# A change to a kernel

A Trainium2 kernel in Tile. Each change is traced through the code before it is run; then its result is given, and at the end why.

## The inputs

From the reference program:

~~~python
D_MODEL = 1024
BATCH = 1
SEQ = 512
DEPTH = 2
CHUNK = 64
QBLOCK = 128
N_A = DEPTH // 2
N_B = DEPTH - N_A
FOX_HEADS = 16
FOX_HEAD_DIM = 64
FOX_WIDTH = FOX_HEADS * FOX_HEAD_DIM
MLA_HEADS = 16
MLA_NOPE = 128
MLA_ROPE = 64
MLA_V = 128
KV_LORA = 256
Q_LORA = 768
ROPE_THETA = 10000.0
D_FF = 2816
CONV_W = 3
EPS = 1e-6
N_EVEN = (DEPTH + 1) // 2
N_ODD = DEPTH // 2
NSA_HEADS = 8
HEAD_DIM = 64
KV_GROUPS = 2
HEADS_PER_GROUP = NSA_HEADS // KV_GROUPS
N_BRANCH = 3
CMP_BLOCK = 32
CMP_STRIDE = 16
CMP_HIDDEN = 128
SEL_BLOCK = 64
SEL_TOPK = 8
WINDOW = 512
Q_BLOCK = 128
FORCE_BONUS = 1e4
NEG = -1e30
POOL_WIDTH = D_MODEL // 2
POOL_WINDOWS = (2, 4, 8, 16)
POOL_GROUPS = len(POOL_WINDOWS)
POOL_GROUP_DIM = POOL_WIDTH // POOL_GROUPS
NSA_WIDTH = NSA_HEADS * HEAD_DIM
KV_WIDTH = KV_GROUPS * HEAD_DIM
GATE_WIDTH = NSA_HEADS * N_BRANCH
IN_WIDTH = NSA_WIDTH + N_BRANCH * 2 * KV_WIDTH + GATE_WIDTH + POOL_WIDTH
MIX_WIDTH = NSA_WIDTH + POOL_WIDTH
CONV_WIDTH = 31
def setup_inputs(seed=0):
    out = dict(first_inputs(seed))
    for name, value in second_inputs(seed + 1).items():
        if name != "x":
            out[name + "_2"] = value
    return out
def setup_inputs(seed=0):
    import zlib
    import numpy as np
    out = dict(_drawn_inputs(seed))
    spreads = {}
    factors = {'fox_norm': 8.0,
     'kv_in_norm': 8.0,
     'kv_norm': 8.0,
     'mla_norm': 8.0,
     'q_norm': 8.0,
     'ffn_norm': 4.072,
     'ffn_conv_b': 8.0,
     'cmp_pos_k_2': 22.455,
     'conv_b_pw1_2': 5.916,
     'conv_b_dw_2': 3.107,
     'conv_ln_b_2': 6.224,
     'conv_b_pw2_2': 3.853}
    for name, (base, spread) in spreads.items():
        noise = np.random.default_rng([zlib.crc32(name.encode()), seed]).standard_normal(out[name].shape)
        drawn = base * np.exp(spread * noise) if base else spread * noise
        out[name] = __import__('jax').numpy.asarray(drawn.astype(out[name].dtype))
    for name, factor in factors.items():
        out[name] = (out[name] * factor).astype(out[name].dtype)
    return out
~~~

## The kernel

This version passes the check below. Parts that the changes do not touch are left out, as marked.

~~~python
from contextlib import ExitStack
import numpy as np
import concourse.bass as bass
import concourse.tile as tile
from concourse import mybir
from concourse._compat import with_exitstack
F32 = mybir.dt.float32
F32R = mybir.dt.float32r
AF = mybir.ActivationFunctionType
OP = mybir.AluOpType
AX = mybir.AxisListType
PSUM = bass.MemoryType.PSUM
P = 128
T = 512
D = 1024
NC8 = D // P
NQ = T // P
FF = 2816
HF = FF // P
RAW = 1024
NEGM = -1e30
EPS = 1e-6
_INS = [
# ... lines 24 to 30 left out
_VECS = {}
def _blocks(w, col_sets):
    k = w.shape[0] // P
    r = w.reshape(k, P, w.shape[1])
    return np.ascontiguousarray(
        np.stack([r[:, :, c].transpose(1, 0, 2).reshape(P, -1) for c in col_sets])
    )
def _cols(*starts, n=P):
    return np.concatenate([np.arange(s, s + n) for s in starts])
def _pad_rows(a, rows=P):
    out = np.zeros((rows, a.shape[1]), a.dtype)
    out[: a.shape[0]] = a
    return out
def _lay_out(i):
    g = {n: np.asarray(i[n]) for n in _INS}
    o = {}
    o["xt"] = np.ascontiguousarray(g["x"][0].T.reshape(NC8, P, T).transpose(1, 0, 2).reshape(P, -1))
    vec = []
    at = 0
    def add(name, a):
        nonlocal at
        _VECS[name] = (at, a.shape[1])
        at += a.shape[1]
        vec.append(_pad_rows(a))
    def fm(v):
        return v.reshape(-1, P).T
    add("fox_norm", fm(g["fox_norm"][0]))
    add("kv_in", fm(g["kv_in_norm"]))
# ... lines 59 to 83 left out
    def per_tile(w):
        return _blocks(w, [_cols(m * P) for m in range(w.shape[1] // P)])
    def pairs(w, half):
        return _blocks(w, [_cols(j * P + s) for j in range(half // P) for s in (0, half)])
    w = g["w_fox_in"][0]
    o["fox_qk"] = pairs(w[:, : 2 * D], D)
# ... lines 90 to 133 left out
    o["mix_p"] = np.concatenate([_blocks(mo[512 + h * 256 : 768 + h * 256], [_cols(b * T, n=T) for b in range(2)]) for h in range(2)])
    o["pw1"] = pairs(g["conv_w_pw1_2"][0], D)
    o["pw2"] = per_tile(g["conv_w_pw2_2"][0])
    q = np.arange(P)[:, None]
    c = np.arange(T)[None, :] - 384
    f = np.float32
    o["c_ident"] = np.eye(P, dtype=f)
    o["c_causal"] = np.where(c <= q, 0.0, NEGM).astype(f)
    o["c_chunk"] = np.where(c < (q // 64 + 1) * 64, 0.0, NEGM).astype(f)
    o["c_alibi"] = np.stack(
        [np.where(c <= q, f(2.0 ** -(h + 1)) * (c - q).astype(f), NEGM).astype(f) for h in range(8)]
    )
    inv = f(10000.0) ** (-np.arange(0, 64, 2, dtype=f) / f(64))
    ang = (np.arange(T, dtype=f)[:, None] * inv[None, :]).astype(f)
    cs, sn = np.cos(ang).T, np.sin(ang).T
    o["c_rope"] = np.ascontiguousarray(
        np.concatenate([np.tile(cs, (4, 1)), np.concatenate([-sn, sn, -sn, sn])], axis=1).astype(f)
    )
    n = np.arange(32)[None, None, :]
    t = (np.arange(NQ)[None, :, None] * P + np.arange(P)[:, None, None])
    dist = t - (n * 16 + 31)
    ok = (dist >= 0) & (n < 31)
    o["c_cmp"] = np.concatenate(
        [np.where(ok, -dist.astype(f), 256.0 * NEGM).reshape(P, -1), (t[:, :, 0] >= 31).astype(f)], axis=1
    ).astype(f)
    o["c_inv"] = np.tile(
        np.concatenate([1.0 / np.minimum(np.arange(16) + 1.0, wd) for wd in (2, 4, 8, 16)])[None], (P, 1)
    ).astype(f)
    return o
PRIO_DMA = 300
PRIO_W = 100
FOX_NS = 2100.0
MLA_NS = 4000.0
NSA_NS = 900.0
def NORM(V, G):
    return G
CONV_V = 0.65
CONV_ON = [(0, "g"), (1, "v"), (2, "g"), (3, "v"), (4, "g"), (5, "v"), (6, "p"), (7, "p")]
EDGE = 1.0
class _Fill:
    def __init__(self, due=0.0):
        self.q = []
        self.due = 0.0
        self.left = due
    def push(self, name, gen, at=None):
        self.q.insert(len(self.q) if at is None else at, (name, gen))
    def run(self, ns):
        self.due += ns
        while self.q and self.due > 0:
            try:
                step = next(self.q[0][1])
                self.due -= step
                self.left -= step
            except StopIteration:
                self.q.pop(0)
        if not self.q:
            self.due = 0.0
    def share(self, part):
        self.run(max(self.left, 0.0) * part)
    def _all(self, gen):
        for step in gen:
            self.left -= step
    def need(self, name):
        while any(n == name for n, _ in self.q):
            self._all(self.q.pop(0)[1])
    def drain(self):
        while self.q:
            self._all(self.q.pop(0)[1])
@with_exitstack
def _body(ctx, tc, a, out, stop=None):
    nc = tc.nc
    V, S, G, PE = nc.vector, nc.scalar, nc.gpsimd, nc.tensor
    cp = ctx.enter_context(tc.tile_pool(name="cp", bufs=1))
    wp = ctx.enter_context(tc.tile_pool(name="wp", bufs=3))
    xp = ctx.enter_context(tc.tile_pool(name="xp", bufs=1))
    tp = ctx.enter_context(tc.tile_pool(name="tp", bufs=1))
    ps = ctx.enter_context(tc.tile_pool(name="ps", bufs=8, space=PSUM))
    def phase(name):
        return tc.tile_pool(name=name, bufs=1, reuse_waits="tile")
    def bank(name="acc"):
        return ps.tile([P, T], F32, tag="ps", name=name)
    nvec = a["vecs"].shape[1]
    vecs = cp.tile([P, nvec], F32, name="vecs")
    x = xp.tile([P, NC8, T], F32, name="x")
    xs = [xp.tile([P, NC8, T], F32R, name="xs" + s) for s in "hl"]
    ident = cp.tile([P, P], F32, name="ident")
    nc.sync.dma_start(vecs[:, :NC8], a["vecs"][:, :NC8])
    def load_x():
        for c in range(NC8):
            nc.sync.dma_start(x[:, c], a["xt"][:, c * T : (c + 1) * T])
            if c == 1:
                yield
        nc.sync.dma_start(ident, a["c_ident"])
        nc.sync.dma_start(vecs[:, NC8:], a["vecs"][:, NC8:])
        yield
    ones = cp.tile([P, P], F32, name="ones")
    G.memset(ones, 1.0)
    mhalf = cp.tile([P, NQ], F32, name="mhalf")
    G.memset(mhalf, -0.5)
    def vec(name, j, rows=P):
        o = _VECS[name][0] + j
        return vecs[:rows, o : o + 1]
    def bc(t):
        return t.bitcast(F32)
    def split(hi, lo, src, scale=None):
        if scale is None:
            S.copy(hi, src)
            V.tensor_sub(lo, src, bc(hi))
        else:
            S.activation(hi, src, AF.Copy, scale=scale)
            V.scalar_tensor_tensor(lo, src, scale, bc(hi), op0=OP.mult, op1=OP.subtract)
    def load(src, k):
        n = src.shape[-1]
        with tc.high_priority(offset=PRIO_DMA):
            raw = wp.tile([P, RAW], F32, tag="raw", name="raw", bufs=3)
            nc.sync.dma_start(raw[:, :n], src)
        with tc.high_priority(offset=PRIO_W):
            hi = wp.tile([P, RAW], F32R, tag="hi", name="hi")
            lo = wp.tile([P, RAW], F32R, tag="lo", name="lo")
            split(hi[:, :n], lo[:, :n], raw[:, :n])
        return [z[:, :n].rearrange("p (k c) -> p k c", k=k) for z in (hi, lo)]
    def mm3(acc, lh, ll, rh, rl, first, last):
        PE.matmul(acc, lh, rh, start=first, stop=False)
        PE.matmul(acc, lh, rl, start=False, stop=False)
        PE.matmul(acc, ll, rh, start=False, stop=last)
    STEP = 3 * 216.0
    def lin(acc, w, act, ks, cols, first=True, last=True, w0=0):
        wh, wl = w
        ah, al = act
        for n, k in enumerate(ks):
            mm3(acc, wh[:, k - w0, cols], wl[:, k - w0, cols], ah[:, k], al[:, k],
                first and n == 0, last and n == len(ks) - 1)
            yield STEP
    def go(gen):
        for _ in gen:
            pass
    def sl(m, n=P):
        return slice(m * n, (m + 1) * n)
    class Stats:
        def __init__(self):
            self.s = None
        def add(self, src, on=None, scale=1.0):
            sq = tp.tile([P, T], F32, name="sq", tag="sq", bufs=3)
            if on is None:
                S.activation(sq, src, AF.Square, scale=scale)
            else:
                on.tensor_mul(sq, src, src)
            if self.s is None:
                self.s = tp.tile([P, T], F32, name="ssum", tag="sq", bufs=3)
                G.tensor_copy(self.s, sq)
            else:
                G.tensor_add(self.s, self.s, sq)
        def sums(self):
            pt = bank("pst")
            for i in range(NQ):
                PE.matmul(pt[:, i : i + 1], self.s[:, sl(i)], ones[:, 0:1], start=True, stop=True)
            return pt[:, :NQ]
    def rsqrt(dst, src, n, eps):
        v = tp.tile([P, NQ], F32, name="var", tag="var", bufs=2)
        V.tensor_scalar(v, src, 1.0 / n, eps, op0=OP.mult, op1=OP.add)
        G.tensor_tensor(dst, v, mhalf, op=OP.pow)
    def spread(r, pool, name):
        dg = tp.tile([P, T], F32, name="dg", tag="sq", bufs=3)
        for i in range(NQ):
            V.tensor_scalar(dg[:, sl(i)], ident, r[:, i : i + 1], None, op0=OP.mult)
        pr = bank("pr")
        PE.matmul(pr, ones, dg, start=True, stop=True)
        rb = pool.tile([P, T], F32, name=name, tag=name)
        S.copy(rb, pr)
        return rb
    class Norm:
        def __init__(self, st, n, pool, name, tiles=2):
            self.st, self.n, self.pool, self.name = st, n, pool, name
            self.left = tiles
            self.put_off = []
            self.t = self.b = None
        def step(self):
            if self.t is None:
                self.t = self.pool.tile([P, NQ], F32, name=self.name + "t", tag=self.name + "t", bufs=2)
                self.square(self.t)
            elif self.b is None:
                self.b = spread(self.t, self.pool, self.name)
                for f in self.put_off:
                    f()
                self.put_off = []
        def square(self, t):
            rsqrt(t, self.st.sums(), self.n, EPS)
        def tick(self):
            self.left -= 1
            if self.left <= 0:
                self.step()
        def after(self, f):
            if self.b is None:
                self.put_off.append(f)
            else:
                f()
        def force(self):
            self.step()
            self.step()
    def hl(pool, n, name, bufs=1):
        return [pool.tile([P, n, T], F32R, name=name + s, tag=name + s, bufs=bufs) for s in "hl"]
    rp = ctx.enter_context(tc.tile_pool(name="rp", bufs=1))
    def split_x(gname, dst=None, st=None, square_on=None):
        dst = dst or xs
        for c in range(NC8):
            split(dst[0][:, c], dst[1][:, c], x[:, c], vec(gname, c))
            if st is not None:
                st.add(x[:, c], square_on)
    def norm_in(gname, square_on=None):
        st = Stats()
        split_x(gname, None, st, square_on)
        return Norm(st, D, rp, "r")
    def add_x(c, acc):
        V.tensor_add(x[:, c], x[:, c], acc)
    def out_proj(name, act, nk, per, blocks, b0=0, k0=0, late=False):
        ah, al = [z[:, k0 : k0 + nk] for z in act]
        for b in range(0, blocks, 2):
            tiles = []
            for bb in (b, b + 1):
                w = load(a[name][b0 + bb], nk)
                for m in range(per):
                    tiles.append((bank(), w, sl(m), bb * per + m))
                    if not late:
                        acc = tiles[-1][0]
                        yield from lin(acc, w, (ah, al), range(nk), sl(m))
                        add_x(bb * per + m, acc)
            if late:
                for ks in (range(nk - 1), range(nk - 1, nk)):
                    for acc, w, cols, m in tiles:
                        yield from lin(acc, w, (ah, al), ks, cols, ks[0] == 0, ks[-1] == nk - 1)
                        if ks[-1] == nk - 1:
                            add_x(m, acc)
    own = [slice(0, 64), slice(64, P)]
    def stack_q(f, s, name, pool):
        t = pool.tile([P, T], F32R, name=name, tag=name)
        S.copy(t[own[s]], f[own[s]])
        V.tensor_sub(t[own[1 - s]], f[own[s]], bc(t[own[s]]))
        return t
    def stack_k(f, s, ka, kl):
        S.copy(ka[own[s]], f[own[s]])
        V.tensor_copy(ka[own[1 - s]], f[own[s]])
        V.tensor_sub(kl[own[s]], f[own[s]], bc(ka[own[s]]))
    class Head:
        def __init__(self, pool, score, mask, scale, value, done, rows_scale=None, po=None):
            self.__dict__.update(locals())
        def scores(self):
            pool = self.pool
            nm = pool.tile([P, NQ], F32, name="nm", tag="nm", bufs=3)
            sm = pool.tile([P, NQ], F32, name="sm", tag="sm", bufs=3)
            self.p = []
            for i in range(NQ):
                n = P * (i + 1)
                acc = bank("sc")
                self.score(acc[:, :n], i, n)
                lg = pool.tile([P, n], F32, name=f"lg{i}", tag=f"lg{i}", bufs=2)
                V.tensor_tensor_reduce(out=lg, in0=acc[:, :n], in1=self.mask[:, T - n :], scale=-self.scale,
                                       scalar=3e38, op0=OP.add, op1=OP.min, accum_out=nm[:, i : i + 1])
                S.activation(lg, lg, AF.Exp, bias=nm[:, i : i + 1], scale=-1.0, accum_out=sm[:, i : i + 1])
                self.p.append(lg)
            rc = pool.tile([P, NQ], F32, name="rc", tag="rc", bufs=3)
            V.reciprocal(rc, sm)
            if self.rows_scale is not None:
                V.tensor_mul(rc, rc, self.rows_scale)
            for i in range(NQ):
                NORM(V, G).tensor_scalar(self.p[i], self.p[i], rc[:, i : i + 1], None, op0=OP.mult)
        def transposes(self):
            self.pt = []
            for j in range(NQ):
                n = T - P * j
                pt = bank("pt")
                for i in range(j, NQ):
                    PE.transpose(pt[:, sl(i - j)], self.p[i][:, sl(j)], ident)
                ph = self.pool.tile([P, n], F32R, name=f"ph{j}", tag=f"ph{j}")
                pl = self.pool.tile([P, n], F32R, name=f"pl{j}", tag=f"pl{j}")
                split(ph, pl, pt[:, :n])
                self.pt.append((ph, pl))
        def values(self):
            po = self.po or [bank("po"), True]
            for j in range(NQ):
                vh, vl = self.value(j)
                mm3(po[0][:, P * j :], vh, vl, *self.pt[j], po[1] and j == 0, self.done is not None and j == NQ - 1)
            po[1] = False
            if self.done is not None:
                self.done(po[0])
    def pipeline(prep, n, fill):
        hs = [prep(0)]
        weight = [EDGE if t < 2 or t >= n else 1.0 for t in range(n + 2) for _ in range(3)]
        weight[-1] = 0.0
        for t in range(n + 2):
            for part in range(3):
                here = weight.pop(0)
                fill.share(here / max(here + sum(weight), 1.0))
                if part == 0 and t < n:
                    hs[t].scores()
                if part == 1:
                    if t + 1 < n:
                        hs.append(prep(t + 1))
                    if t >= 2:
                        hs[t - 2].values()
                if part == 2 and 1 <= t <= n:
                    hs[t - 1].transposes()
    def fox():
        with ExitStack() as es:
            pool = es.enter_context(phase("f_x"))
            cm = pool.tile([P, T], F32, name="cm")
            nc.sync.dma_start(cm, a["c_causal"])
            qb = [pool.tile([P, T], F32R, name=f"qb{s}") for s in range(2)]
            kb = [pool.tile([P, T], F32R, name=f"kb{s}") for s in range(2)]
            for s in range(2):
                G.memset(bc(qb[s]), 0.0)
                G.memset(bc(kb[s]), 0.0)
                G.memset(bc(qb[s][64 - 64 * s : 66 - 64 * s]), 1.0)
            vs, fs = {}, {}
            o = hl(pool, 8, "o")
            cum = pool.tile([16, 2, T], F32R, name="cum")
            wf = load(a["fox_f"][0], NC8)
            next(x_loads)
            w0 = load(a["fox_qk"][0], NC8)
            next(x_loads)
            w1 = load(a["fox_qk"][1], NC8)
            norm = norm_in("fox_norm", V)
            accs = [bank("pf"), bank("pq"), bank("pk")]
            for k in range(NC8):
                for acc, w, m in zip(accs, (wf, w0, w1), (16, P, P)):
                    mm3(acc[:m], w[0][:, k, :m], w[1][:, k, :m], xs[0][:, k], xs[1][:, k], k == 0, k == NC8 - 1)
            norm.step()
            def forget():
                z = pool.tile([16, T], F32, name="z", tag="qf", bufs=4)
                z2 = pool.tile([16, T], F32, name="z2", tag="qf", bufs=4)
                V.tensor_mul(z, accs[0][:16], norm.b[:16])
                V.tensor_scalar(z, z, vec("b_f", 0, 16), -1.0, op0=OP.add, op1=OP.mult)
                S.activation(z2, z, AF.Abs)
                S.activation(z2, z2, AF.Exp, scale=-1.0)
                S.activation(z2, z2, AF.Ln, bias=1.0)
                V.scalar_tensor_tensor(z, z, 0.0, z2, op0=OP.max, op1=OP.add)
                V.tensor_tensor_scan(out=z2, data0=z, data1=z, initial=0.0, op0=OP.add, op1=OP.bypass)
                V.tensor_copy(cum[:, 0], z2)
                V.tensor_sub(cum[:, 1], z2, bc(cum[:, 0]))
            def qk_out(p, m, acc):
                f = pool.tile([P, T], F32, name="qf", tag="qf", bufs=4)
                if m == 0:
                    fs[p] = [f]
                    V.scalar_tensor_tensor(f, acc, 0.125, norm.b, op0=OP.mult, op1=OP.mult)
                else:
                    fs[p].append(f)
                    V.tensor_mul(f, acc, norm.b)
            norm.after(forget)
            norm.after(lambda: qk_out(0, 0, accs[1]))
            norm.after(lambda: qk_out(0, 1, accs[2]))
            def v_task(c):
                v = vs[c] = [pool.tile([P, NQ, 256], F32R, name="v" + s, tag="v" + s, bufs=2) for s in "hl"]
                acv = [bank("pv") for _ in range(NQ)]
                for kh in range(2):
                    wh, wl = load(a["fox_v"][c * 2 + kh], 4)
                    for i in range(NQ):
                        for k in range(4):
                            kk = kh * 4 + k
                            mm3(acv[i][:, :256], xs[0][:, kk, sl(i)], xs[1][:, kk, sl(i)], wh[:, k],
                                wl[:, k], kk == 0, kk == 7)
                            yield STEP / 2
                    norm.tick()
                for i in range(NQ):
                    split(v[0][:, i], v[1][:, i], acv[i][:, :256], norm.t[:, i : i + 1])
            def qk_task(p):
                for m in range(2):
                    w = load(a["fox_qk"][2 * p + m], NC8)
                    acc = bank("pq")
                    yield from lin(acc, w, xs, range(NC8), sl(0))
                    qk_out(p, m, acc)
            fill = _Fill(7 * 16 * STEP + 3 * 16 * STEP + 32 * STEP)
            go(v_task(0))
            norm.force()
            for p in range(1, 8):
                fill.push(("qk", p), qk_task(p))
                if p % 2 == 0:
                    fill.push(("v", p // 2), v_task(p // 2))
                if p == 6:
                    fill.push("out0", out_proj("fox_out", o, 4, 2, 4))
            def prep(h):
                p, s = divmod(h, 2)
                fill.need(("qk", p))
                f = fs[p]
                rw = own[s]
                qa = stack_q(f[0], s, f"qa{s}", pool)
                V.tensor_copy(qb[s][rw], f[0][rw])
                ka = pool.tile([P, T], F32R, name=f"ka{s}", tag=f"ka{s}")
                stack_k(f[1], s, ka, kb[s])
                e0 = 64 - 64 * s
                nc.sync.dma_start(bc(kb[s][e0 : e0 + 2]), bc(cum[h : h + 1]))
                def score(acc, i, n):
                    PE.matmul(acc, qa[:, sl(i)], ka[:, :n], start=True, stop=False)
                    PE.matmul(acc, qb[s][:, sl(i)], kb[s][:, :n], start=False, stop=True)
                def value(j):
                    fill.need(("v", p // 2))
                    return [z[:, j, sl(p % 2)] for z in vs[p // 2]]
                def done(po):
                    split(o[0][rw, p], o[1][rw, p], po[rw])
                return Head(pool, score, cm, 1.0, value, done)
            pipeline(prep, 16, fill)
            fill.drain()
            go(out_proj("fox_out", o, 4, 2, 4, 4, 4, True))
    def ffn(wi, wo, gname, convw, l):
        with phase(wi) as pool:
            norm = norm_in(gname)
            hs = hl(pool, HF, "h")
            ys = {}
            def evict(t, acc):
                j, m = divmod(t, 2)
                y = ys[m] = pool.tile([P, T], F32, name=f"y{m}", tag=f"y{m}", bufs=2)
                if convw:
                    u = pool.tile([P, T], F32, name="u", tag="u", bufs=2)
                    V.tensor_mul(u, acc, norm.b)
                    jj = j + HF * m
                    S.activation(y, u, AF.Identity, scale=vec(f"cw{l}2", jj), bias=vec(f"cb{l}", jj))
                    for sh in (1, 2):
                        V.scalar_tensor_tensor(y[:, sh:], u[:, : T - sh], vec(f"cw{l}{2 - sh}", jj), y[:, sh:],
                                               op0=OP.mult, op1=OP.add)
                else:
                    V.tensor_mul(y, acc, norm.b)
                if m == 1:
                    g, v = ys[0], ys[1]
                    S.activation(g, g, AF.Silu)
                    V.tensor_mul(g, g, v)
                    split(hs[0][:, j], hs[1][:, j], g)
# ... lines 558 to 569 left out
    def conv_ffn(l):
        ffn(f"ffn_in{l}", f"ffn_out{l}", f"ffn_norm{l}", True, l)
    def swiglu(l):
        ffn(f"swi_in{l}", f"swi_out{l}", f"ffn2_{l}", False, l)
    def mla():
        with ExitStack() as es:
# ... lines 576 to 578 left out
            kra = kp.tile([P, T], F32R, name="kra")
            krl = [kp.tile([P, T], F32R, name=f"krl{s}") for s in range(2)]
            for s in range(2):
                G.memset(bc(krl[s]), 0.0)
            cm = kp.tile([P, T], F32, name="cm")
            nc.sync.dma_start(cm, a["c_chunk"])
            cr = kp.tile([P, T], F32, name="cr")
            sr = kp.tile([P, T], F32, name="sr")
            def tables(rb):
                for n, t in enumerate((cr, sr)):
                    nc.sync.dma_start(t, a["c_rope"][:, sl(n, T)])
                    V.tensor_mul(t, t, rb)
            def rotate(acc, pool, rows=P):
                sw = pool.tile([P, T], F32, name="sw", tag="qf", bufs=2)
                for b in range(0, rows, 64):
                    S.copy(sw[b : b + 32], acc[b + 32 : b + 64])
                    S.copy(sw[b + 32 : b + 64], acc[b : b + 32])
                t1 = pool.tile([P, T], F32, name="t1", tag="t1", bufs=2)
                V.tensor_mul(t1[:rows], acc[:rows], cr[:rows])
                V.tensor_mul(sw[:rows], sw[:rows], sr[:rows])
                V.tensor_add(t1[:rows], t1[:rows], sw[:rows])
                return t1
            with phase("m_x") as pool:
                xk = hl(pool, NC8, "xk")
# ... lines 603 to 607 left out
                def low(acc, m, st, dst, gname):
                    f = pool.tile([P, T], F32, name="ckv", tag="qf", bufs=2)
                    V.tensor_mul(f, acc, norm.b)
                    st.add(f)
                    split(dst[0][:, m], dst[1][:, m], f, vec(gname, m))
                def rope_k(acc):
                    tables(norm.b)
                    f = rotate(acc, pool, 64)
                    stack_k(f, 0, kra, krl[0])
                    V.tensor_copy(krl[1][64:], bc(krl[0][:64]))
# ... lines 618 to 637 left out
            pool = es.enter_context(phase("m_a"))
            o = xs
            vs, qk, fr = {}, {}, {}
            def v_task(c):
                wh, wl = load(a["uv"][c], 2)
                v = vs[c] = [pool.tile([P, NQ, 256], F32R, name="v" + s, tag="v" + s, bufs=2) for s in "hl"]
                for i in range(NQ):
                    acc = bank("pv")
                    for k in range(2):
                        mm3(acc[:, :256], lat[0][:, k, sl(i)], lat[1][:, k, sl(i)], wh[:, k], wl[:, k],
                            k == 0, k == 1)
                        yield STEP / 2
                    split(v[0][:, i], v[1][:, i], acc[:, :256], nl.t[:, i : i + 1])
            def r_task(p):
                w = load(a["uqr"][p], 6)
                acc = bank("pq")
                yield from lin(acc, w, qlat, range(6), sl(0))
                def out():
                    fr[p] = rotate(acc, pool)
                nq.after(out)
                nq.tick()
            def h_task(h):
                w = load(a["uqk"][h], 8)
                res = qk[h] = {}
                def out(nm, acc, r):
                    f = pool.tile([P, T], F32, name="qf", tag="qf", bufs=2)
                    V.tensor_mul(f, acc, r.b)
                    for z in "hl":
                        res[nm + z] = pool.tile([P, T], F32R, name=nm + z, tag=nm + z, bufs=2)
                    split(res[nm + "h"], res[nm + "l"], f)
                for nm, act, n, r, c in (("q", qlat, 6, nq, 0), ("k", lat, 2, nl, 6)):
                    acc = bank("pq")
                    yield from lin(acc, [z[:, c : c + n] for z in w], act, range(n), sl(0))
                    nq.after(lambda nm=nm, acc=acc, r=r: out(nm, acc, r))
                    nq.tick()
            fill = _Fill(16 * 8 * STEP + 8 * (6 + 4) * STEP + 3 * 32 * STEP)
            for h in range(16):
                if h % 2 == 0:
                    fill.push(("r", h // 2), r_task(h // 2))
                fill.push(("h", h), h_task(h))
                if h % 2 == 0:
                    fill.push(("v", h // 2), v_task(h // 2))
            later = {}
            def prep(h):
                p, s = divmod(h, 2)
                fill.need(("r", p))
                nq.force()
                qr = stack_q(fr[p], s, f"qr{s}", pool)
                def score(acc, i, n):
                    fill.need(("h", h))
                    qh, ql, kh, kl = [qk[h][z] for z in ("qh", "ql", "kh", "kl")]
                    mm3(acc, qh[:, sl(i)], ql[:, sl(i)], kh[:, :n], kl[:, :n], True, False)
                    PE.matmul(acc, qr[:, sl(i)], kra[:, :n], start=False, stop=False)
                    PE.matmul(acc, qr[:, sl(i)], krl[s][:, :n], start=False, stop=True)
                def value(j):
                    fill.need(("v", p))
                    return [z[:, j, sl(s)] for z in vs[p]]
                def done(po):
                    c = h % 8
                    if h >= 8:
                        fill.need(("o", h // 4 - 2))
                    split(o[0][:, c], o[1][:, c], po)
                    if h % 4 == 3:
                        n = h // 4
                        late = out_proj("mla_out", o, 4, 2, 4, 4 * n, 4 * (n % 2), n == 3)
                        if n == 3:
                            fill.drain()
                            go(late)
                        else:
                            fill.push(("o", n), late, 1)
                return Head(pool, score, cm, 192.0 ** -0.5, value, done)
            pipeline(prep, 16, fill)
            fill.drain()
    def nsa():
        with ExitStack() as es:
            kp = es.enter_context(phase("n_k"))
            o = hl(kp, 4, "o")
            qs = {}
            ka = {(b, g): kp.tile([P, T], F32R, name=f"ka{b}{g}") for b in range(2) for g in range(2)}
            kl = {(b, g): kp.tile([P, T], F32R, name=f"kl{b}{g}") for b in range(2) for g in range(2)}
# ... lines 718 to 720 left out
            vs = [kp.tile([P, NQ, 256], F32R, name="v" + s) for s in "hl"]
            gates = kp.tile([P, NQ, 24], F32, name="gates")
            ccmp = kp.tile([P, NQ * 32 + NQ], F32, name="ccmp")
            nc.sync.dma_start(ccmp, a["c_cmp"])
            cinv = kp.tile([P, 64], F32, name="cinv")
            nc.sync.dma_start(cinv, a["c_inv"])
            kcs = [kp.tile([P, 64], F32R, name="kc" + s) for s in "hl"]
            G.memset(bc(kcs[1]), 0.0)
            vcs = [kp.tile([P, 4, P], F32R, name="vc" + s) for s in "hl"]
            for s in range(2):
                G.memset(bc(vcs[s]), 0.0)
            pcs = [kp.tile([P, 2, T], F32R, name="pc" + s) for s in "hl"]
            gg = kp.tile([P, NC8], F32, name="gg")
# ... lines 734 to 741 left out
            r1 = kp.tile([P, NQ], F32, name="r1")
            def square(t):
                rsqrt(r1, st1.sums(), D, EPS)
                m2 = tp.tile([P, NQ], F32, name="m2", tag="m2")
                V.tensor_mul(m2, st2.sums(), r1)
                V.tensor_mul(m2, m2, r1)
                rsqrt(t, m2, D, EPS)
                V.tensor_mul(t, t, r1)
            norm.square = square
            def residual():
                rb1 = spread(r1, kp, "r1b")
                for c in range(NC8):
                    V.scalar_tensor_tensor(x[:, c], x[:, c], vec("final", c), rb1, op0=OP.mult, op1=OP.mult)
            with phase("n_x") as pool:
                w2 = pool.tile([P, P], F32, name="w2")
                nc.sync.dma_start(w2, a["cw2"][0])
                w2h = pool.tile([P, 2, P], F32R, name="w2h")
                w2l = pool.tile([P, 2, P], F32R, name="w2l")
                for d in range(2):
                    split(w2h[:, :, own[d]], w2l[:, :, own[d]], w2.rearrange("p (s d) -> p s d", s=2))
                def c_proj(m):
# ... lines 763 to 765 left out
                    def out():
                        bl = pool.tile([P, 16, 2, 32], F32, name="bl")
                        for g in range(2):
                            kst = pool.tile([P, T + 16], F32, name="kst", tag="kst")
# ... lines 770 to 772 left out
                            V.tensor_mul(kst[64:, : T - 1], acc[rw, 1:], norm.b[rw, 1:])
                            o_ = _VECS["pos_k" if m == 0 else "pos_v"][0]
                            for n0 in range(2):
                                cc = sl(n0, 8)
# ... lines 777 to 779 left out
                        bh[m] = pool.tile([P, 16, 64], F32R, name="bh", tag="bh", bufs=2)
                        bo[m] = pool.tile([P, 16, 64], F32R, name="bo", tag="bo", bufs=2)
# ... lines 782 to 785 left out
                def c_mlp(m):
# ... lines 787 to 793 left out
                    hd = pool.tile([P, 64], F32, name="hd")
                    S.activation(hd, ph[:, :64], AF.Gelu_apprx_tanh)
                    if m == 0:
                        hh = pool.tile([P, 64], F32R, name="hh")
                        ho = pool.tile([P, 64], F32R, name="ho")
# ... lines 799 to 804 left out
                    else:
                        hh = pool.tile([P, 2, 4, 32], F32R, name="hh4")
                        ho = pool.tile([P, 2, 4, 32], F32R, name="ho4")
# ... lines 808 to 817 left out
                def q_proj(m):
                    w = load(a["nsa_q"][m], NC8)
                    acc = bank("pq")
                    yield from lin(acc, w, xs, range(NC8), sl(0))
                    f = pool.tile([P, T], F32, name="qf", tag="qf", bufs=2)
                    V.scalar_tensor_tensor(f, acc, 0.125, norm.b, op0=OP.mult, op1=OP.mult)
                    for g in range(2):
                        qs[g, m] = stack_q(f, g, f"q{g}{m}", kp)
                def vg_proj():
                    accs = [bank("pv") for _ in range(NQ)]
                    for kb_, nk in ((0, 3), (1, 3), (2, 2)):
                        wh, wl = load(a["nsa_vg"][kb_] if kb_ < 2 else a["nsa_vh"][0], nk)
                        for i in range(NQ):
                            for k in range(nk):
# ... lines 832 to 839 left out
                def k_proj(m):
                    w = load(a["nsa_k"][m], NC8)
                    acc = bank("pk")
                    yield from lin(acc, w, xs, range(NC8), sl(0))
                    f = pool.tile([P, T], F32, name="qf", tag="qf", bufs=2)
                    V.tensor_mul(f, acc, norm.b)
                    for g in range(2):
                        stack_k(f, g, ka[m, g], kl[m, g])
                for gen in (c_proj(0), c_proj(1), vg_proj(), q_proj(0), q_proj(1), c_mlp(0), q_proj(2), c_mlp(1), q_proj(3),
                            k_proj(0), k_proj(1)):
                    go(gen)
                residual()
            pool = es.enter_context(phase("n_a"))
            po2 = hl(pool, 2, "po")
            def u_task(gi):
# ... lines 855 to 857 left out
                u = tp.tile([P, T], F32, name="u", tag="sq", bufs=3)
                V.tensor_mul(u, acc, norm.b)
                cur = u
                for st in range(gi + 1):
                    sh = 1 << st
                    nx = tp.tile([P, T], F32, name="nx", tag="sq", bufs=3)
# ... lines 864 to 867 left out
                hd = pool.tile([P, 16], F32, name="hd")
# ... lines 869 to 871 left out
                dh = pool.tile([P, T], F32R, name="dh", tag="dh")
                dl = pool.tile([P, T], F32R, name="dl", tag="dl")
# ... lines 874 to 876 left out
            def y_task(gi):
                pw = load(a["pool_w"][gi], 1)
                acc = bank("py")
                mm3(acc, pw[0][:, 0], pw[1][:, 0], *uu[gi], True, True)
                split(po2[0][:, gi % 2], po2[1][:, gi % 2], acc, vec("pool_scale", gi))
                yield STEP
            clg, csm = {}, {}
            def cmp_scores(g):
# ... lines 885 to 890 left out
                lg = clg[g] = pool.tile([P, NQ * 4, 32], F32, name=f"lg{g + 2}", tag=f"lg{3}", bufs=2)
# ... lines 892 to 896 left out
                mx = pool.tile([P, NQ * 4], F32, name="cmx", tag="cmx")
# ... lines 898 to 900 left out
                sm = pool.tile([P, NQ, 4], F32, name="csm", tag="csm")
# ... lines 902 to 906 left out
            def cmp_t(g):
                pt = bank("pt")
                for i in range(NQ):
                    PE.transpose(pt[:, sl(i)], clg[g][:, 4 * i : 4 * i + 4].rearrange("p r n -> p (r n)"), ident)
                split(pcs[0][:, g], pcs[1][:, g], pt)
            fill = _Fill(4 * 8 * STEP + 4 * STEP + 32 * STEP)
            for name in ("u0", "u1", "y0", "u2", "y1", "u3", "p0", "y2", "y3", "p1"):
                n = int(name[1])
                fill.push(name, u_task(n) if name[0] == "u" else y_task(n) if name[0] == "y" else
                          out_proj("mix_p", po2, 2, 4, 2, 2 * n, 0, n == 1))
            heads = [(r, g, b) for r in range(4) for g in range(2) for b in range(2)]
            state = {}
            def prep(t):
                r, g, b = heads[t]
                h = g * 4 + r
                if b == 0:
                    bias = state["bias", h] = pool.tile([P, T], F32, name="abias", tag="abias", bufs=2)
                    nc.sync.dma_start(bias, a["c_alibi"][h])
                def score(acc, i, n):
                    PE.matmul(acc, qs[g, r][:, sl(i)], ka[b, g][:, :n], start=True, stop=False)
                    PE.matmul(acc, qs[g, r][:, sl(i)], kl[b, g][:, :n], start=False, stop=True)
                def value(j):
                    if b == 0 and j == 0:
                        mm3(state[h][0], vcs[0][:, r], vcs[1][:, r], pcs[0][:, g], pcs[1][:, g], True, False)
                    return [z[:, j, sl(b)] for z in vs]
                def done(po):
                    split(o[0][own[g], r], o[1][own[g], r], po[own[g]])
                hd = Head(pool, score, state["bias", h], 1.0, value, done if b else None, gates[:, :, h * 3 + 1 + b])
                base = hd.values
                def values():
                    if b == 0:
                        state[h] = [bank("po"), False]
                    hd.po = state[h]
                    base()
                hd.values = values
                return hd
            cmp_scores(0)
            fill.run(4000.0)
            cmp_scores(1)
            fill.run(4000.0)
            cmp_t(0)
            cmp_t(1)
            pipeline(prep, 16, fill)
            fill.drain()
            go(out_proj("mix_o", o, 4, 2, 4, late=True))
    def conformer():
        with ExitStack() as es:
            zp = es.enter_context(phase("c_z"))
            zc = zp.tile([P, NC8, T], F32, name="zc")
            cmean = zp.tile([P, T], F32, name="cmean")
            s1 = zp.tile([P, T], F32, name="s1")
            d1 = zp.tile([P, T], F32, name="d1")
# ... lines 959 to 961 left out
            with phase("c_x") as pool:
                def conv_vector(j, z):
                    y = zc[:, j]
                    S.activation(y, z, AF.Identity, scale=vec("w_dw", j * 31 + 30), bias=vec("b_dw", j))
                    for k in range(30):
                        sh = 30 - k
                        V.scalar_tensor_tensor(y[:, sh:], z[:, : T - sh], vec("w_dw", j * 31 + k), y[:, sh:],
                                               op0=OP.mult, op1=OP.add)
                        yield 660.0
                def conv_pool(j, z):
# ... lines 972 to 974 left out
                    for k in range(33):
                        if k < 30:
                            sh = 30 - k
                            pr = pool.tile([P, T], F32, name="pr", tag="pr", bufs=4)
# ... lines 979 to 984 left out
                def conv_pe(j, z):
                    zh = pool.tile([P, T + 30], F32R, name="zh", tag="zh", bufs=2)
                    zl = pool.tile([P, T + 30], F32R, name="zl", tag="zl", bufs=2)
                    for t in (zh, zl):
                        G.memset(bc(t[:, :30]), 0.0)
                    split(zh[:, 30:], zl[:, 30:], z)
                    acc = bank("pcv")
                    dg = []
                    for k in range(31 + DG):
                        if k < 31:
                            dh = pool.tile([P, P], F32R, name="dh", tag="dh", bufs=DG + 2)
                            dl = pool.tile([P, P], F32R, name="dl", tag="dl", bufs=DG + 2)
                            split(dh, dl, ident, vec("w_dw", j * 31 + k))
                            dg.append((dh, dl))
                        if k >= DG:
                            kk = k - DG
                            mm3(acc, *dg[kk], zh[:, kk : kk + T], zl[:, kk : kk + T], kk == 0, kk == 30)
                            yield STEP
                    S.activation(zc[:, j], acc, AF.Identity, bias=vec("b_dw", j))
                DG = 6
                bg = {"v": _Fill(), "g": _Fill(), "p": _Fill()}
                def beside(gen):
                    for ns in gen:
                        bg["v"].run(ns * CONV_V)
                        bg["g"].run(ns)
                def evict(j, acc, acg):
                    sg = pool.tile([P, T], F32, name="sg", tag="sg", bufs=2)
                    V.tensor_mul(sg, acg, norm.b)
                    S.activation(sg, sg, AF.Sigmoid, bias=vec("b_pw1", 8 + j))
                    z = pool.tile([P, T], F32, name="z", tag="z", bufs=5)
                    V.tensor_mul(z, acc, norm.b)
                    V.scalar_tensor_tensor(z, z, vec("b_pw1", j), sg, op0=OP.add, op1=OP.mult)
                    on = dict(CONV_ON)[j]
                    bg[on].push(j, {"v": conv_vector, "g": conv_pool, "p": conv_pe}[on](j, z))
                for j, _ in CONV_ON:
                    accs = []
                    for m in range(2):
                        w = load(a["pw1"][2 * j + m], NC8)
                        accs.append(bank())
                        beside(lin(accs[m], w, xs, range(NC8), sl(0)))
                        norm.tick()
                    norm.after(lambda j=j, accs=accs: evict(j, *accs))
                for _, gen in bg["p"].q:
                    beside(gen)
                bg["v"].drain()
                bg["g"].drain()
            pool = es.enter_context(phase("c_y"))
            order = [j for j, _ in CONV_ON]
            for n, j in enumerate(order[:-1]):
                if n == 0:
                    continue
                V.tensor_add(s1, zc[:, order[0]] if n == 1 else s1, zc[:, j])
            pm = bank("pm")
            PE.matmul(pm, ones, s1, start=True, stop=True)
            S.activation(cmean, pm, AF.Copy, scale=1.0 / (D - P))
            st = Stats()
            for n, j in enumerate(order):
                V.tensor_sub(zc[:, j], zc[:, j], cmean)
                st.add(zc[:, j])
                if n:
                    V.tensor_add(d1, zc[:, order[0]] if n == 1 else d1, zc[:, j])
            rt = pool.tile([P, NQ], F32, name="lnt")
            dt = pool.tile([P, NQ], F32, name="lnd")
            d2 = pool.tile([P, NQ], F32, name="lnd2")
            pd = bank("pd")
            for i in range(NQ):
                PE.matmul(pd[:, i : i + 1], d1[:, sl(i)], ones[:, 0:1], start=True, stop=True)
            V.tensor_scalar(dt, pd[:, :NQ], 1.0 / D, None, op0=OP.mult)
            V.tensor_mul(d2, dt, dt)
            sq = st.sums()
            V.scalar_tensor_tensor(d2, sq, 1.0 / D, d2, op0=OP.mult, op1=OP.subtract)
            rsqrt(rt, d2, 1.0, 1e-5)
            V.tensor_mul(dt, dt, rt)
            rb = spread(rt, pool, "lnr")
            db = spread(dt, pool, "lndr")
            for c in range(NC8):
                V.tensor_mul(zc[:, c], zc[:, c], rb)
                V.tensor_sub(zc[:, c], zc[:, c], db)
                S.activation(zc[:, c], zc[:, c], AF.Silu, scale=vec("ln_g", c), bias=vec("ln_b", c))
                split(xs[0][:, c], xs[1][:, c], zc[:, c])
            for ms in ((0, 1, 2), (3, 4, 5), (6, 7)):
# ... lines 1066 to 1072 left out
    def final(gname):
        st = Stats()
        for c in range(NC8):
            st.add(x[:, c])
        norm = Norm(st, D, rp, "r")
        norm.force()
        for c in range(NC8):
            V.scalar_tensor_tensor(x[:, c], x[:, c], vec(gname, c), norm.b, op0=OP.mult, op1=OP.mult)
    stages = [fox, lambda: conv_ffn(0), mla, lambda: conv_ffn(1), lambda: None, nsa, lambda: swiglu(0),
              conformer, lambda: swiglu(1), lambda: final("final2")]
    lo, hi_ = stop or (0, len(stages))
    x_loads = load_x()
    if lo:
        for _ in x_loads:
# ... lines 1087 to 1091 left out
def kernel(**inputs):
# ... lines 1093 to 1096 left out
    aps = {
        n[3:]: nc.dram_tensor(n, v.shape, mybir.dt.from_np(v.dtype), kind="ExternalInput").ap()
        for n, v in arrays.items()
    }
    out = nc.dram_tensor("out_t", (P, NC8 * T), F32, kind="ExternalOutput").ap()
# ... lines 1102 to 1104 left out
    y = np.asarray(r.results[0]["out_t"])
    return np.ascontiguousarray(y.reshape(P, NC8, T).transpose(2, 1, 0).reshape(1, T, D))
~~~

## The check

Each version is built for the chip and then run in the instruction-level simulator with its race detector on. The run must end, and the outputs must be finite and agree with the reference within bounds. A version can fail by a data race, a semaphore race, a deadlock, NaN or inf, wrong values, a read of memory that it has not written, or a refusal by the build. The simulator fills memory that was never written with NaN and refuses most reads of bytes that still belong to an earlier tile. Tile gives a tile its slot at its first write; tiles of one tag take their slots in the order in which the code first writes them, while other ready work may be reordered; a deadlock over slots is found when the kernel is built.

## Change 1, to the kernel above

~~~diff
--- before.py
+++ after.py
@@ -169,7 +169,7 @@
     return G
 CONV_V = 0.65
 CONV_ON = [(0, "g"), (1, "v"), (2, "g"), (3, "v"), (4, "g"), (5, "v"), (6, "p"), (7, "p")]
-EDGE = 1.0
+EDGE = 3.0
 class _Fill:
     def __init__(self, due=0.0):
         self.q = []
~~~

### Trace

1. One hunk: `EDGE = 1.0` becomes `EDGE = 3.0`. Its only printed use is `weight = [EDGE if t < 2 or t >= n else 1.0 ...]` in `pipeline`. With n=16 the list holds 54 entries; t=0, 1, 16, 17 now weigh 3 and the final entry 0. No shape or index changes. What moves is the code position of `fill` work against `scores`, `values` and `transposes`, in fox, mla and nsa. This touches tags `ps` (8 banks), `qf`, `v*`, `qh/ql/kh/kl`.

2. Totals. The weights summed to 53 and now sum to 11·3+42 = 75. `share` hands out `left` in proportion, so the completed fraction is units passed over 75. After t=1 that is 18/75, where it was 6/53. Fill work runs further ahead early.

3. fox: does a fill step read or overwrite too early? The total is 192 STEP, 2.56 per unit. `out0` starts at 144 STEP, or when `need(("qk", 7))` forces it at t=13. It reads `o` pairs 0..3, completed by `values(7)` at t=9, so the data exists. `fs[2]` first takes `fs[0]`'s `qf` slots after 24 STEP, at t=1 part 0; `prep(1)` read `fs[0]` at t=0 part 1. `fs[3]` comes at 56 STEP (t=3), after `prep(3)` at t=2. `v(2)` is written at 96 STEP, about t=8; `values(3)` ran at t=5. Fox closes on these orders.

4. mla: the fill total is 128+80+96 = 304 STEP. `prep(0)` forces r0 (6), leaving 298, or 3.97 per unit. The 96 STEP for `o` tasks are counted but not pushed until `values(3)`, so the projections absorb that time. Queue ends after r0: h0 8, v0 12, h1 20, r1 26, h2 34, v1 38, h3 46, r2 52, h4 60, v2 64, h5 72, r3 78, h6 86, v3 90.

5. First trips. t=0 part 0: 11.9, so h0 and v0, then `scores(0)`. t=0 part 2: 35.8, so h2 is out; its `qh` slots come from h0, already read. t=1 part 0: 47.7, so h3 is written before the code of `scores(1)`. Tags `qh/ql/kh/kl` have `bufs=2`, so h3 awaits `scores(1)`. Does that cycle? `scores(1)` needs banks; h3's q and k move into `qf` tiles, so only r2 holds one, and `scores(1)` proceeds.

6. t=1 part 2: 71.5. v2 is fully emitted. Its `vh/vl` have `bufs=2`, so `vs[2]` takes `vs[0]`'s slot, whose last reader is `values(1)` at t=3 part 1. All four `acc = bank("pv")` of v2 must wait for `split(v[0][:, i], ...)`: 4 banks held until then. h5's q and k add two. At t=2 part 0, r3 makes seven; `scores(2)` gets the eighth and recycles it. It releases qk[2], h4's splits finish, `qf` frees, and h5's two accumulators move into `qf` tiles. This trip closes.

7. h5's splits now wait for h3's slots, read by `scores(3)` at t=3 part 0. Both `qf` slots (`bufs=2`) stay with h5's two `f` tiles. r3's `rotate` needs `sw`, tag `qf`, so r3's bank stays held. t=2 part 1 gives 79.5 and starts h6's q. `values(0)` and `transposes(1)` fit in the remaining banks and release them.

8. t=3 part 0: 22 units, 87.4 STEP, before `self.score` of head 3. h6 is finished: its q and k each need a `qf` tile behind `sw`, so both banks are held. v3 has emitted acc 0 and begun acc 1. v3's acc 0 waits for `vs[1]`'s slot, read by `values(2)` and `values(3)` at t=4 and 5.

9. Banks held: v2 4, r3 1, h6 q 1, h6 k 1, v3 acc 0 1 = 8 of `bufs=8`. v3's acc 1 is the ninth, and `scores(3)`'s `bank("sc")` is written after it. Who can free one? v2 needs `values(1)`, which needs a later `po` bank. r3 and h6 need `scores(3)`, which needs a later bank. v3 needs `values(2)` and `values(3)`, later still. Since tiles of one tag take slots in code order, reordering other work cannot break this.

10. Does the old weight reach the same point? At t=3 part 0 it stood at about 58 STEP, in h4, before v2. That count agrees with the passing version.

11. nsa comes after the cycle; its u, y and p tasks see the same front loading, and u_task is partly left out. It cannot alter the finding.

12. Forecast: a circular wait over PSUM slots in mla around t=3, independent of schedule and found when the kernel is built. Fox's operand order holds, so nothing ranks above it.

Verdict before the run: it deadlocks (chance of passing: 6 in 100).

### Result

The version deadlocked.

~~~text
DeadlockException: Deadlock detected!
Tile qr1_6882 (needed by I-6883, InstTensorCopy from kernel.py::369) is waiting for a slot of tag 'qr1' (without tag= or offset=, a tile's tag is its name) of pool 'm_a' (bufs=1); all of that tag's slots are held by qr1_6554.
Tile vh_6351 (needed by I-6360, InstActivation from kernel.py::243) is waiting for a slot of tag 'vh' (without tag= or offset=, a tile's tag is its name) of pool 'm_a' (bufs=2); all of that tag's slots are held by vh_5925, vh_6138.
Tile sw_6532 (needed by I-6533, InstTensorCopy from kernel.py::594) is waiting for a slot of tag 'qf' of pool 'm_a' (bufs=2); all of that tag's slots are held by qf_6414, qf_6457.
Tile qh_6416 (needed by I-6418, InstTensorCopy from kernel.py::240) is waiting for a slot of tag 'qh' (without tag= or offset=, a tile's tag is its name) of pool 'm_a' (bufs=2); all of that tag's slots are held by qh_6203, qh_6325.
Tile kh_6459 (needed by I-6461, InstTensorCopy from kernel.py::240) is waiting for a slot of tag 'kh' (without tag= or offset=, a tile's tag is its name) of pool 'm_a' (bufs=2); all of that tag's slots are held by kh_6216, kh_6341.
Tile hi_6911 (needed by I-6913, InstTensorCopy from kernel.py::240) is waiting for a slot of tag 'hi' (without tag= or offset=, a tile's tag is its name) of pool 'wp' (bufs=3); all of that tag's slots are held by hi_6635, hi_6723, hi_6815.
Tile pv_6650 (needed by I-6651, InstMatmult from kernel.py::256) is waiting for a slot of tag 'ps' of pool 'ps' (bufs=8); all of that tag's slots are held by pq_6469, pq_6547, pq_6620, pv_6353, pv_6362, pv_6371, pv_6380, pv_6641.
Tile raw_7197 (needed by I-7198, InstDMACopy from kernel.py::249) is waiting for a slot of tag 'raw' (without tag= or offset=, a tile's tag is its name) of pool 'wp' (bufs=3); all of that tag's slots are held by raw_6909, raw_7027, raw_7089.
If the tiles on a line above must be live at the same time, raise bufs= for their tag or give some of them another tag.
[cut]
~~~

## Trying a fix

Step 9 found it: `pv_6650` is v3's second accumulator; v2 holds `pv_6353` to `pv_6380`, r3 and h6 `pq_6469`, `pq_6547`, `pq_6620`, v3 `pv_6641`. `vh_6351`, `sw_6532` and `qh_6416` are steps 6 and 7. The message is cut. Heads must be queued as slots come due.

~~~diff
--- before.py
+++ after.py
@@ -672,5 +672,7 @@
                     nq.tick()
             fill = _Fill(16 * 8 * STEP + 8 * (6 + 4) * STEP + 3 * 32 * STEP)
-            for h in range(16):
+            def ahead(h):
+                if h >= 16:
+                    return
                 if h % 2 == 0:
                     fill.push(("r", h // 2), r_task(h // 2))
@@ -678,8 +680,10 @@
                 if h % 2 == 0:
                     fill.push(("v", h // 2), v_task(h // 2))
+            ahead(0)
             later = {}
             def prep(h):
                 p, s = divmod(h, 2)
                 fill.need(("r", p))
+                ahead(h + 1)
                 nq.force()
                 qr = stack_q(fr[p], s, f"qr{s}", pool)
~~~

`prep(h)` comes after `scores(h - 1)`, so head h+1 is queued only once the last readers of its `qh` to `kl` slots are in the code. A v task may still come before `values` frees its slot, but it holds only 4 of 8 banks, and the `pq` banks drain. `EDGE` stays 3.0. The new risk is the `o` tasks' place in a shorter queue; `need` still finds them. The nsa fill tasks, partly left out, likely wait on no pipeline tile but banks. Chance of passing: 88 in 100.

The patched version passed the check.

The run confirms that the circular wait is gone with `EDGE = 3.0`; the patched version was not run on a chip. The patch cures the fault, though "must be queued" is too strong: the message itself offers more `bufs=`. Given up is fill more than one head ahead in `mla`: at t=3 part 0 at most 64 STEP are out. The forecast guessed at left-out nsa lines; the pass agrees with it.

## Why change 1 failed

Slots of one tag are taken in the order in which the code first writes their tiles; the check states this. A later `scores` or `values` therefore cannot overtake a fill accumulator waiting for a bank, even when that later code would free the banks. Before the change the smaller share at t=3 part 0 ended inside h4, so v2 had not begun there.

On a chip. The build stops while the instructions are being ordered, so no program exists and nothing reaches a chip.

The trace in hindsight. Steps 8 and 9 decided the case and hold: 87.4 STEP passes h6's end at 86 and reaches v3's second accumulator, after eight banks are taken. The message also bears out step 7. The `hi`, `raw` and `qr1` waits, which the trace leaves out, are knock-on effects. The patched version keeps `EDGE = 3.0` and passes, which agrees with step 3 on fox. Step 11 did not need the omitted lines of `u_task`: nsa comes after the cycle.

To carry over. When a change moves queued work earlier in a kernel whose PSUM tag is shared, count the banks held by accumulators that wait for slots of other tags, and check that a bank is still left for the code which frees those slots, where that code needs one later in the same tag.
